# A change to a kernel

A Trainium2 kernel in raw Bass. Each change is traced through the code before it is run; then its result is given, and at the end why.

## The inputs

From the reference program:

~~~python
D_MODEL = 1024
BATCH = 1
SEQ = 256
DEPTH = 2
PLE_DIM = 256
N_NORMS = 6
EPS = 1e-6
D_RNN = 1024
N_RNN_BLOCKS = 16
RNN_BLOCK = D_RNN // N_RNN_BLOCKS
CONV_WIDTH = 4
LRU_C = 8.0
N_DIFF_HEADS = 8
DIFF_HEAD_DIM = 64
DIFF_V_DIM = 2 * DIFF_HEAD_DIM
D_QK = N_DIFF_HEADS * 2 * DIFF_HEAD_DIM
D_ATTN = N_DIFF_HEADS * DIFF_V_DIM
ROPE_THETA = 10000.0
Q_BLOCK = 128
D_FF = 3584
N_EXPERTS = 8
TOP_K = 2
N_DENSE_LAYERS = (DEPTH + 1) // 2
N_MOE_LAYERS = DEPTH // 2
D_IN = 2 * D_RNN + 2 * D_QK + D_ATTN + 2 * D_MODEL
SPLIT_POINTS = (D_RNN, 2 * D_RNN, 2 * D_RNN + D_QK, 2 * D_RNN + 2 * D_QK,
                2 * D_RNN + 2 * D_QK + D_ATTN, 2 * D_RNN + 2 * D_QK + D_ATTN + D_MODEL)
kernel_name = 'hybrid_rglru_diffattn_moe_block'
~~~

The reference program's inputs, by name, type and shape:

~~~text
x: float32 [1, 256, 1024]
p: float32 [2, 1, 256, 256]
positions: int32 [1, 256]
norm_g: float32 [2, 6, 1024]
w_in: float32 [2, 1024, 7168]
conv_w: float32 [2, 4, 1024]
conv_b: float32 [2, 1024]
lru_wa: float32 [2, 16, 64, 64]
lru_ba: float32 [2, 1024]
lru_wx: float32 [2, 16, 64, 64]
lru_bx: float32 [2, 1024]
lru_lam: float32 [2, 1024]
diff_lambda: float32 [2, 4, 64]
subln_g: float32 [2, 128]
w_proj_a: float32 [2, 1024, 1024]
w_proj_b: float32 [2, 1024, 1024]
w_out: float32 [2, 1024, 1024]
ffn_w_gate: float32 [1, 1024, 3584]
ffn_w_up: float32 [1, 1024, 3584]
ffn_w_down: float32 [1, 3584, 1024]
router_w: float32 [1, 1024, 8]
moe_w_gate: float32 [1, 8, 1024, 3584]
moe_w_up: float32 [1, 8, 1024, 3584]
moe_w_down: float32 [1, 8, 3584, 1024]
ple_w_proj: float32 [2, 256, 1024]
ple_w_gate: float32 [2, 1024, 1024]
~~~

## The kernel

This version passes the check below. Parts that the changes do not touch are left out, as marked.

~~~python
import math
from contextlib import ExitStack
import numpy as np
import concourse.bass as bass
from concourse import mybir
ALU = mybir.AluOpType
ACT = mybir.ActivationFunctionType
AX = mybir.AxisListType
F32 = mybir.dt.float32
F32R = mybir.dt.float32r
I32 = mybir.dt.int32
P = 128
D = 1024
# ... lines 14 to 56 left out
def bass_hybrid_rglru_diffattn_moe(nc, x, p, positions, norm_g, w_in, conv_w, conv_b, lru_wa, lru_ba, lru_wx,
# ... lines 58 to 61 left out
    with ctx:
# ... lines 63 to 87 left out
        SPLAM = keep("SPLAM", [P, DEPTH * KT])
        GSUB = keep("GSUB", [P, DEPTH])
# ... lines 90 to 111 left out
        HHL = at("HHL", a0, [P, 2, KT, SEQ], F32R)
        HH, HL = HHL[:, 0], HHL[:, 1]
# ... lines 114 to 131 left out
        Q = at("Q", o_q, [P, KT, SEQ])
        K = at("K", o_q + 8 * KB, [P, KT, SEQ])
        SGB = at("SGB", o_q + 8 * KB, [P, BLK, D])
        V = at("V", o_q + 16 * KB, [P, BLK, D])
        o_sga = o_q + 24 * KB
        SGA = at("SGA", o_sga, [P, BLK, D])
# ... lines 138 to 147 left out
        YBH, YBL = HH, HL
# ... lines 149 to 157 left out
        ZG = (at("ZG0", o_q + 4 * KB, [P, D]), at("ZG1", a1 + 60 * KB, [P, D]), at("ZG2", o_q + 12 * KB, [P, D]),
              at("ZG3", o_q + 4 * KB, [P, D]), at("ZG4", a0 + 52 * KB, [P, D]), at("ZG5", o_q + 12 * KB, [P, D]))
        ZGB = {2: at("ZGB2", o_q + 16 * KB, [P, D]), 5: at("ZGB5", o_sga, [P, D])}
# ... lines 161 to 179 left out
        S = at("S", o_m + 2 * KB, [P, SEQ])
# ... lines 181 to 186 left out
        WNOW = at("WNOW", o_l + 160, [P, 1])
# ... lines 188 to 209 left out
        BZ, DZ, RZ, BX, DX, RC = range(6)
        LAST = STAT[:, 20:21]
        HALVED = STAT[:, 21:23]
# ... lines 213 to 215 left out
        B = [ctx.enter_context(nc.psum_tensor(f"bank{i}", [P, 512], F32)) for i in range(8)]
# ... lines 217 to 295 left out
        s_hf = sem("s_hf")
        s_hh = sem("s_hh")
        s_hl = sem("s_hl")
# ... lines 299 to 344 left out
        m_t = sem("m_t")
        m_th = sem("m_th")
        m_tl = sem("m_tl")
        s_out = sem("s_out")
        def eva(layer, u):
            return 12 * layer + (u + 1 if u < 2 else u - 3)
        def evd(layer, u):
            return 8 * layer + (u - 1 if u < 6 else u - 11)
        def by_tokens(c):
            return c < 2 or 14 <= c < 16 or 20 <= c < 36
        def unit(c, blk):
            return c - c % 2 + blk
        def unit_bank(u):
            return u % 3
        def column_half(c):
            return c // 2 % 2 if c >= 20 else c // 14
        def first_block(layer, c):
            return 10 * layer + (c // 14 if c < 16 else (c - 20) // 2 + 2) + 1
        def rows(w):
            return w.rearrange("(k p) n -> p k n", p=P)
        def straight(bank):
            return bank[:, :].rearrange("p (n a) -> p a n", a=2)
        def by_halves(row):
            return row.rearrange("p (a n) -> p a n", a=2)
        def half(h):
            return slice(512 * h, 512 * h + 512)
        def order(n, b, h):
            return 2 * b + h + 1 if n in (1, 4) else 2 * h + b + 1
        def zcount(n, b, h):
            return 4 * n + order(n, b, h)
        def xcount(n, b, h):
            return 4 * n + 2 * b + h + 1
        def pcount(n, b, h):
# ... lines 378 to 385 stand in the diff
        ROOTS = (0, 2, 4, 5)
        LG, RANK, O1, O2, W1, W2, RK, CNT, TMP = range(9)
        def rt(n):
            return RT[:, n, :, :]
        def rt1(n):
            return RT[:, n, :, 0:1]
        over, count, zero = RT[:, CNT, 0, :], RT[:, CNT, 1, :], RT[:, TMP, 0, :]
        Z_BANK = ((4, 5), (6, 7))
        FIRST_FFN = ((0, 1), (2, 4))
        RING_FFN = ((0, 1), (6, 7), (2, 3))
        M_BANK = ((6, 7), (3, 5))
        PP_BANK = ((0, 4), (1, 5))
        PP_LAST = (5, 0)
        T_BANK = (((4, 6), (5, 7)), ((2, 3), (2, 3)), ((2, 3), (2, 3)), ((6, 7), (2, 3)), ((2, 3), (2, 3)),
                  ((6, 7), (2, 3)))
        TURN_BANK = (3, 7)
        @block.sync
        def _(sp):
            def load(b, jobs, src, k):
                if isinstance(jobs, int) and b + FFN * jobs < RAW:
                    pass
                else:
                    sp.wait_ge(s_lo, 2 * (b - RAW + 1) + 2 * FFN * jobs)
                sp.dma_start(raw[b % RAW][:, :].rearrange("p (k n) -> p k n", k=k), src).then_inc(s_w[b % RAW], 16)
            def mixer(layer):
                b = BASE[layer]
                wi = rows(w_in[layer])
                for c in range(28):
                    if layer == 0 and c == 1:
                        sp.wait_ge(s_ld1, 16 * N_LD1)
                    if layer == 0 and c == 2:
                        sp.dma_start(DL[:, :, :],
                                     diff_lambda.rearrange("l j d -> (l j) d").partition_broadcast(P)).then_inc(s_ld2, 16)
# ... lines 419 to 485 left out
        def _(pool):
# ... lines 487 to 535 left out
            def gain_row(dst, layer, n, s):
                pool.dma_start(dst[:, :], norm_g[layer, n:n + 1].partition_broadcast(P)[:, 0, :]).then_inc(s, 16)
# ... lines 538 to 596 left out
            def chosen():
# ... lines 598 to 600 left out
                link(g.tensor_tensor(rt(W2), rt(O2), rt(O1), ALU.subtract))
# ... lines 602 to 606 left out
            def places():
# ... lines 608 to 612 left out
                link(g.tensor_tensor(shift, count, index, ALU.subtract))
# ... lines 614 to 682 left out
            for b in range(BLK):
                for c, dst in enumerate((FACC, FTWO)):
                    pool.indirect_dma_start(dst[:, b, :], None, y_rows[:, :],
# ... lines 686 to 694 left out
        def _(act):
# ... lines 696 to 702 left out
            def load(dst, src, s):
                act.dma_start(dst, src).then_inc(s, 16)
# ... lines 705 to 713 left out
            def hi(b, jobs=0, parts=range(2)):
                act.wait_ge(s_w[b % RAW], 16 * (b // RAW + 1) + 16 * (FFN // RAW) * jobs)
                for e in parts:
# ... lines 717 to 719 left out
                    nc.scalar.activation(whi[b % SPL][:, r], raw[b % RAW][:, r], ACT.Copy).then_inc(s_hi, 1)
            def gcol(layer, n, t):
                i = (layer * N_NORMS + n) * KT + t
                return V1[:, i:i + 1]
# ... lines 724 to 736 left out
                elif n == 1:
                    if (b, h) == (1, 1):
                        act.wait_ge(s_pe, 2 * (FFN0 + FFN))
                    else:
                        act.wait_ge(s_z, 3 + 2 * b + h)
                    square(B[Z_BANK[b][h]][:, :], ssz(b, h), s_zq)
                else:
                    act.wait_ge(s_zp, pcount(n, b, h))
                    src = FACC if n == 4 else Z[n // 3]
                    square(src[:, b, part(0) if n != 4 and (b, h) == (1, 1) else half(h)], ssz(b, h), s_zq)
            def root_z(n, b):
                act.wait_ge(s_zb, 2 * n + b + 1)
                halved = n in (2, 5) and b == 1
                if halved:
                    act.wait_ge(s_zd, n // 3 + 1)
                else:
                    act.wait_ge(s_zq, zcount(n, b, 1))
                nc.scalar.activation(stat(DZ, b), LAST[:, 0:1] if halved else ssz(b, 1), ACT.Sqrt, bias=stat(BZ, b),
                                     scale=1.0 / D).then_inc(s_zs, 1)
            def square_x(m, b):
                for h in range(2):
                    if m:
                        act.wait_ge(s_xn, xcount(m - 1, b, h))
                    else:
                        act.wait_ge(s_ldx[b], 16)
                    square(X[:, b, half(h)], ssx(b, h), s_xq)
            def root_x(m, b):
                act.wait_ge(s_xb, 2 * m + b + 1)
                act.wait_ge(s_xq, 4 * m + 2 * b + 2)
                nc.scalar.activation(stat(DX, b), ssx(b, 1), ACT.Sqrt, bias=stat(BX, b),
                                     scale=1.0 / D).then_inc(s_xs, 1)
            def gained(m, b, h, dst, s):
                layer, n = m // 3, 2 * (m % 3)
                act.wait_ge(s_tp, tcount(m, b, h))
# ... lines 771 to 779 stand in the diff
                square_x(0, b)
            for b in range(BLK):
                root_x(0, b)
            hi(0)
            act.wait_ge(s_r0, 1)
            act.wait_ge(s_sgn, 4)
            nc.scalar.activation(SIN[:, :], TT[:, 0, :], ACT.Sin, scale=SGN[:, 0:1]).then_inc(s_r1, 1)
            nc.scalar.activation(COS[:, :], TT[:, 1, :], ACT.Sin).then_inc(s_r1, 1)
            act.wait_ge(s_tq, 1)
            nc.scalar.activation(V1[:, :], B[3][:, 0:98], ACT.Copy).then_inc(s_tc, 1)
            nc.scalar.activation(V2[:, :], B[3][:, 128:256], ACT.Copy).then_inc(s_tc, 1)
            act.wait_ge(s_tc, 2)
            high(0, 0, 0)
            high(0, 0, 1)
            hi(1)
            high(0, 1, 0)
            high(0, 1, 1)
            hi(2)
            def constants():
                act.wait_ge(s_c0, 1)
                nc.scalar.activation(SM[:, 0:16], SM[:, 16:32], ACT.Exp).then_inc(s_c1, 1)
                nc.scalar.activation(SM[:, 64:68], SM[:, 68:72], ACT.Exp).then_inc(s_c1, 1)
                for n in range(2):
                    act.wait_ge(s_tq, 2 + n)
                    nc.scalar.activation(PF[:, n, :, :], B[4 + n][:, :].rearrange("p (t s) -> p t s", t=2),
                                         ACT.Copy).then_inc(s_tc, 1)
            tables = [0]
            def table(f):
                if tables[0]:
                    act.wait_ge(s_tb, tables[0])
                tables[0] += 1
                nc.scalar.activation(JUNK[:, :], EPSC[:, :], f).then_inc(s_tb, 1)
            def pair(t, i):
# ... lines 813 to 817 left out
            def by_blocks(dst):
                return dst.rearrange("p t (a n) -> p t a n", a=2)
            def gate_functions(layer, j):
                for t in (2 * j, 2 * j + 1):
                    act.wait_ge(s_gt, KT * layer + t + 1)
                    bank = B[3 if t % 2 == 0 else 7]
                    col = layer * KT + t
                    link(nc.scalar.activation(T2[:, t, :], bank[:, 0:SEQ], ACT.Sigmoid, bias=V2[:, 80 + col:81 + col]))
                    nc.scalar.activation(IG[:, t, :], bank[:, SEQ:], ACT.Sigmoid, bias=V2[:, 96 + col:97 + col])
                    if layer == 0 and t == 0:
                        act.wait_ge(s_c2, 1)
                    nc.scalar.activation(TH[:, t, :], T2[:, t, :], ACT.Tanh,
                                         scale=SPLAM[:, col:col + 1]).then_inc(s_ga, 1)
            def decays(layer, g):
                for t in range(4 * g, 4 * g + 4):
                    col = layer * KT + t
                    ins = nc.scalar.activation(T2[:, t, :], T2[:, t, :], ACT.Exp, scale=SPNEG[:, col:col + 1])
                ins.then_inc(s_al, 1)
            def evict(layer, c, blk):
# ... lines 837 to 842 left out
                if c < 16:
                    act.wait_ge(s_rc, 6 * layer + 2)
                    nc.scalar.activation(by_halves(V[:, blk, half(h)]), src, ACT.Copy,
                                         scale=stat(RC, blk)).then_inc(s_eva, 1)
                else:
# ... lines 848 to 852 left out
                    dst = SGA if c < 24 else SGB
                    nc.scalar.activation(by_halves(dst[:, blk, half(h)]), src, ACT.Tanh,
                                         scale=HALVED[:, blk:blk + 1]).then_inc(s_tg, 1)
            def merged_high(layer, h, blk):
                act.wait_ge(s_mt, 4 * layer + 2 * h + blk + 1)
                nc.scalar.activation(YAH[:, 4 * h:4 * h + 4, P * blk:P * blk + P],
                                     B[M_BANK[h][blk]][:, :].rearrange("p (t s) -> p t s", t=4), ACT.Copy,
                                     scale=0.5).then_inc(s_mh, 1)
            def mixer(layer):
                b = BASE[layer]
                for c in range(MIX - 4):
# ... lines 864 to 868 left out
                    if 0 <= h < HEADS:
# ... lines 870 to 873 left out
                        nc.scalar.activation(WT[:, h % 2, :], B[6][:, 0:384], ACT.Copy).then_inc(s_wc, 1)
                    h = c - 19
                    if 0 <= h < HEADS:
# ... lines 877 to 880 left out
                        nc.scalar.activation(OALL[:, h, :, :], B[7][:, 0:SEQ].rearrange("p (a n) -> p a n", a=2),
                                             ACT.Copy)
# ... lines 883 to 890 left out
                    if 6 <= c < 14:
# ... lines 892 to 895 left out
                        nc.scalar.activation(by_blocks(QT[:, i % 3, :, :]), in_order(c % 3),
                                             ACT.Copy).then_inc(s_eva, 1)
# ... lines 898 to 900 left out
                    elif c == 25:
                        act.wait_ge(s_y, layer + 1)
                        nc.scalar.activation(YAH[:, :, :], GEL[:, :, :], ACT.Copy).then_inc(s_yh, 1)
# ... lines 904 to 912 left out
                    if 0 <= h < HEADS:
# ... lines 914 to 916 left out
                        for m in range(2):
                            nc.scalar.activation(sc[:, P * m:P * m + P], sc[:, P * m:P * m + P], ACT.Exp,
                                                 bias=AMX[:, q, m:m + 1], scale=HD ** -0.5,
                                                 accum_out=ASUM[:, q, m:m + 1])
                        for m in range(2):
                            r = sc[:, SEQ * (m + 1):SEQ * (m + 2)]
                            ins = nc.scalar.activation(r, r, ACT.Exp, bias=AMX[:, q, 2 + m:3 + m], scale=HD ** -0.5,
                                                       accum_out=ASUM[:, q, 2 + m:3 + m])
                        ins.then_inc(s_ex, 1)
                    if c == 27:
                        act.wait_ge(s_oc, HEADS * (layer + 1))
                        nc.scalar.activation(HSD[:, :], HSQ[:, :], ACT.Sqrt, bias=EPSC[:, 0:1],
                                             scale=1.0 / P).then_inc(s_os, 1)
                    if c in (29, 30):
                        g = c - 29
                        act.wait_ge(s_ot, 2 * layer + g + 1)
                        for i in (2 * g, 2 * g + 1):
                            ins = nc.scalar.activation(YBH[:, 2 * i:2 * i + 2, :], bank2(4 + i), ACT.Copy,
                                                       scale=GSUB[:, layer:layer + 1])
# ... lines 936 to 942 left out
            def split_p(layer):
                nc.scalar.activation(PHI[:, :, :], PF[:, layer, :, :], ACT.Copy).then_inc(s_ph, 1)
            def embed(layer, b, h):
# ... lines 946 to 949 left out
                nc.scalar.activation(by_halves(PP[layer][:, b, half(h)]), straight(B[PP_BANK[b][h]]),
                                     ACT.Copy).then_inc(s_pp, 1)
            def gate_part(layer, jobs, q):
# ... lines 953 to 957 left out
                nc.scalar.activation(Z[layer][:, 1, part(q)], B[PP_LAST[q]][:, 0:256], ACT.Sigmoid,
                                     scale=stat(RC, 1)).then_inc(s_pg, 1)
            def gate(layer, jobs, b, h):
# ... lines 961 to 966 left out
                nc.scalar.activation(by_halves(Z[layer][:, b, half(h)]), straight(B[PP_BANK[b][h]]), ACT.Sigmoid,
                                     scale=stat(RC, b)).then_inc(s_pg, 1)
# ... lines 969 to 989 left out
            def dense(s, b, it):
                for n in range(2):
                    nb = b + n + SPL
                    act.wait_ge(s_w[nb % RAW], 16 * (nb // RAW + 1) + 32 * it)
                    for e in range(2):
                        act.wait_ge(s_pe, 2 * (b + n) + e + 1 + 24 * it)
                        r = slice(HC * e, HC * e + HC)
                        nc.scalar.activation(whi[nb % SPL][:, r], raw[nb % RAW][:, r], ACT.Copy).then_inc(s_hi, 1)
# ... lines 998 to 1001 left out
                nc.scalar.activation(FH[:, bass.ds(2 * s, 2), :] if not isinstance(s, int) else pair(FH, s),
                                     FA[:, q, :].rearrange("p (t s) -> p t s", t=2), ACT.Copy).then_inc(f_h, 1)
# ... lines 1004 to 1060 left out
            gained(4, 0, 0, HF, s_hf)
            gained(4, 0, 1, HF, s_hf)
# ... lines 1063 to 1065 left out
            gained(4, 1, 0, HF, s_hf)
            gained(4, 1, 1, HF, s_hf)
# ... lines 1068 to 1074 left out
            def first_high(u):
                act.wait_ge(r_t, u + 1)
                nc.scalar.activation(XGH[:, 4 * u:4 * u + 4, :],
                                     B[TURN_BANK[u]][:, :].rearrange("p (t s) -> p t s", t=4),
                                     ACT.Copy).then_inc(m_gh, 1)
# ... lines 1080 to 1090 left out
            def job(j, last):
                nc.scalar.activation(JUNK[:, :], EPSC[:, :], ACT.Silu)
                for c in range(FFN):
                    if c == FFN - 1:
# ... lines 1095 to 1097 left out
                        for h in range(2):
                            nc.scalar.activation(by_halves(Y[:, half(h)]), straight(B[4 + h]), ACT.Copy,
                                                 scale=WNOW[:, 0:1]).then_inc(m_y, 1)
# ... lines 1101 to 1107 left out
                    if c - 1 in TURN_M:
                        f = TURN_M.index(c - 1)
                        act.wait_ge(m_t, 7 * j + f + 1)
                        nc.scalar.activation(ATH[:, 4 * f:4 * f + 4, :], B[6][:, :].rearrange("p (t s) -> p t s", t=4),
                                             ACT.Copy).then_inc(m_th, 1)
                    if c in TURN_X:
                        u = TURN_X.index(c)
                        act.wait_ge(m_g, 2 * j + u + 1)
                        nc.scalar.activation(XGH[:, 4 * u:4 * u + 4, :],
                                             B[7][:, :].rearrange("p (t s) -> p t s", t=4), ACT.Copy).then_inc(m_gh, 1)
# ... lines 1118 to 1144 left out
            gate_part(1, jobs, 0)
            square_z(5, 0, 1)
            square_z(5, 1, 1)
            gate_part(1, jobs, 1)
            table(ACT.Sqrt)
            root_z(5, 0)
            root_z(5, 1)
        @block.vector
        def _(dve):
            chain = [0]
            def mark(ins):
                chain[0] += 1
                ins.then_inc(s_dc, 1)
                return chain[0]
            def link(ins):
                dve.wait_ge(s_dc, mark(ins))
            v = nc.vector
            def pair(t, i):
                return t[:, 2 * i:2 * i + 2, :]
            def bank2(n):
                return B[n][:, :].rearrange("p (t s) -> p t s", t=2)
            def lo(b, jobs=0):
                for e in range(2):
                    lo_half(b, e, jobs)
            def lo_half(b, e, jobs=0):
                dve.wait_ge(s_hi, 2 * b + e + 1 + 2 * FFN * jobs)
                r = slice(HC * e, HC * e + HC)
                v.tensor_tensor(wlo[b % SPL][:, r], raw[b % RAW][:, r], whi[b % SPL][:, r].bitcast(F32),
                                ALU.subtract).then_inc(s_lo, 1)
            for s, n in ((f_g, 2), (f_a, 2), (m_a, 2), (m_tl, 1)):
                dve.sem_inc(s, n)
            def gcol(layer, n, t):
                i = (layer * N_NORMS + n) * KT + t
# ... lines 1178 to 1191 stand in the diff
            by_power = [0, 0]
            def mean_z(n, b):
                dve.wait_ge(s_zq, zcount(n, b, 0))
                link(v.tensor_scalar(stat(BZ, b), ssz(b, 0), 1.0 / D, EPS, ALU.mult, ALU.add))
                dve.wait_ge(s_zq, zcount(n, b, 1))
                return v.scalar_tensor_tensor(out=stat(BZ, b), in0=ssz(b, 1), scalar=1.0 / D, in1=stat(BZ, b),
                                              op0=ALU.mult, op1=ALU.add)
            def bias_last(n):
                if n == 5:
                    mean_z(n, 1).then_inc(s_zb, 1)
                else:
                    by_power[1] = mark(mean_z(n, 1))
            def mean_last(n):
                dve.wait_ge(s_zd, n // 3 + 1)
                dve.wait_ge(s_dc, by_power[1])
                v.scalar_tensor_tensor(out=stat(BZ, 1), in0=LAST[:, 0:1], scalar=1.0 / D, in1=stat(BZ, 1),
                                       op0=ALU.mult, op1=ALU.add).then_inc(s_zb, 1)
            def mean_x(m, b):
                dve.wait_ge(s_xq, 4 * m + 2 * b + 1)
                link(v.tensor_scalar(stat(BX, b), ssx(b, 0), 1.0 / D, EPS, ALU.mult, ALU.add))
                dve.wait_ge(s_xq, 4 * m + 2 * b + 2)
                v.scalar_tensor_tensor(out=stat(BX, b), in0=ssx(b, 1), scalar=1.0 / D, in1=stat(BX, b), op0=ALU.mult,
                                       op1=ALU.add).then_inc(s_xb, 1)
            def bias_x(m, b):
                dve.wait_ge(s_xq, 4 * m + 2 * b + 1)
                v.tensor_scalar(stat(BX, b), ssx(b, 0), 1.0 / D, EPS, ALU.mult, ALU.add).then_inc(s_xb, 1)
            def inverse_x(m, b):
                dve.wait_ge(s_xs, 2 * ROOTS.index(m) + b + 1)
                v.reciprocal(stat(RC, b), stat(DX, b)).then_inc(s_rc, 1)
            def inverse_row(i, bank):
                dve.wait_ge(s_rt, i)
                link(v.tensor_copy(RINV[:, :], B[bank][:, 0:SEQ]))
            last_g = [[0, 0], [0, 0]]
            def gain_z(n, b, h):
# ... lines 1226 to 1232 left out
                dst = ZGB[n] if b == 1 and n in ZGB else ZG[n]
                if b == 1 and n not in ZGB:
                    dve.wait_ge(s_xn, xcount(n, 0, h))
                last_g[b][h] = mark(v.tensor_tensor(by_halves(dst[:, half(h)]), src, by_halves(GROW[n][:, half(h)]),
# ... lines 1237 to 1250 left out
            def scaled(dst, n):
                src = B[n][:, :].rearrange("p (t n a) -> p t a n", t=2, a=2)
                return v.tensor_tensor(dst.rearrange("p t (a n) -> p t a n", a=2), src,
# ... lines 1254 to 1297 left out
            def rotate(layer, i):
                n = 8 * layer + i
                dst = pair(Q, i) if i < 4 else pair(K, i - 4)
# ... lines 1301 to 1304 left out
                link(v.tensor_tensor(dst, QT[:, i % 3, :, :], cos, ALU.mult))
                v.tensor_tensor(dst, dst, turned, ALU.add).then_inc(s_qr, 1)
# ... lines 1307 to 1337 left out
            def split_heads(layer, g):
                dve.wait_ge(s_ybh, 2 * layer + g + 1)
                for i in (2 * g, 2 * g + 1):
                    ins = v.scalar_tensor_tensor(out=YBL[:, 2 * i:2 * i + 2, :], in0=bank2(4 + i),
                                                 scalar=GSUB[:, layer:layer + 1],
                                                 in1=YBH[:, 2 * i:2 * i + 2, :].bitcast(F32), op0=ALU.mult,
                                                 op1=ALU.subtract)
                ins.then_inc(s_yb, 1)
            def constants():
                dve.wait_ge(s_c1, 2)
                for layer in range(DEPTH):
                    init = 0.8 - 0.6 * math.exp(-0.3 * layer)
                    link(v.tensor_tensor(NLAM[:, layer:layer + 1], SM[:, 65 + 2 * layer:66 + 2 * layer],
                                         SM[:, 64 + 2 * layer:65 + 2 * layer], ALU.subtract))
# ... lines 1352 to 1379 left out
            def merged_low(layer, h, blk):
                dve.wait_ge(s_mh, 4 * layer + 2 * h + blk + 1)
                r = (slice(None), slice(4 * h, 4 * h + 4), slice(P * blk, P * blk + P))
                v.scalar_tensor_tensor(out=YAL[r[0], r[1], r[2]],
                                       in0=B[M_BANK[h][blk]][:, :].rearrange("p (t s) -> p t s", t=4), scalar=0.5,
                                       in1=YAH[r[0], r[1], r[2]].bitcast(F32), op0=ALU.mult,
                                       op1=ALU.subtract).then_inc(s_ml, 1)
            def mixer(layer):
                b = BASE[layer]
                for c in range(MIX - 4):
# ... lines 1390 to 1423 left out
                    if c == 26:
                        dve.wait_ge(s_wt, HEADS * (layer + 1))
                        dve.wait_ge(s_yh, layer + 1)
                        v.tensor_tensor(YAL[:, :, :], GEL[:, :, :], YAH[:, :, :].bitcast(F32),
                                        ALU.subtract).then_inc(s_ya, 1)
# ... lines 1429 to 1450 left out
            def split_p(layer):
                dve.wait_ge(s_ph, layer + 1)
                v.tensor_tensor(PLO[:, :, :], PF[:, layer, :, :], PHI[:, :, :].bitcast(F32),
                                ALU.subtract).then_inc(s_pl, 1)
# ... lines 1455 to 1535 left out
            def dense(s, b, it):
                q = (b - FFN0) // 2 % 2
                fs, fa = (t[:, q, :].rearrange("p (t s) -> p t s", t=2) for t in (FS, FA))
                for n in range(2):
                    nb = b + n + SPL
                    for e in range(2):
                        dve.wait_ge(s_hi, 2 * nb + e + 1 + 24 * it)
                        r = slice(HC * e, HC * e + HC)
                        v.tensor_tensor(wlo[nb % SPL][:, r], raw[nb % RAW][:, r], whi[nb % SPL][:, r].bitcast(F32),
                                        ALU.subtract).then_inc(s_lo, 1)
# ... lines 1546 to 1549 left out
                    else:
                        for t, bank in enumerate(RING_FFN[(b - FFN0 + n) % 3]):
                            out = (FA if n else FS)[:, q, SEQ * t:SEQ * t + SEQ]
                            ins = v.tensor_reduce(out.rearrange("p (a n) -> p a n", a=2),
                                                  B[bank][:, :].rearrange("p (h n a) -> p a n h", h=2, a=2), AX.X,
# ... lines 1555 to 1567 left out
                v.tensor_tensor(FL[:, to, :], fa, FH[:, to, :].bitcast(F32), ALU.subtract).then_inc(f_l, 1)
# ... lines 1569 to 1681 left out
            def first_low(u):
                dve.wait_ge(m_gh, u + 1)
                v.tensor_tensor(XGL[:, 4 * u:4 * u + 4, :],
                                B[TURN_BANK[u]][:, :].rearrange("p (t s) -> p t s", t=4),
                                XGH[:, 4 * u:4 * u + 4, :].bitcast(F32), ALU.subtract).then_inc(m_gl, 1)
# ... lines 1687 to 1692 left out
            def job(j, last):
                for c in range(FFN):
# ... lines 1695 to 1711 left out
                    if c - 1 in TURN_M:
                        f = TURN_M.index(c - 1)
                        dve.wait_ge(m_th, 7 * j + f + 1)
                        v.tensor_tensor(ATL[:, 4 * f:4 * f + 4, :], B[6][:, :].rearrange("p (t s) -> p t s", t=4),
                                        ATH[:, 4 * f:4 * f + 4, :].bitcast(F32), ALU.subtract).then_inc(m_tl, 1)
                    if c in TURN_X:
                        u = TURN_X.index(c)
                        dve.wait_ge(m_gh, 2 * j + 2 + u + 1)
                        v.tensor_tensor(XGL[:, 4 * u:4 * u + 4, :], B[7][:, :].rearrange("p (t s) -> p t s", t=4),
                                        XGH[:, 4 * u:4 * u + 4, :].bitcast(F32), ALU.subtract).then_inc(m_gl, 1)
# ... lines 1722 to 1771 left out
        def _(pe):
# ... lines 1773 to 1775 left out
            def three_turned(dst, w, x, sl_w, sl_x, start, stop):
                wh, wl = w[0][sl_w], w[1][sl_w]
                xh, xl = x[0][sl_x], x[1][sl_x]
                for n, (a, b) in enumerate(((xh, wh), (xh, wl), (xl, wh))):
                    ins = mm(dst, a, turns(b), start=start and n == 0, stop=stop and n == 2, skip_group_check=True)
                return ins
            def three(dst, w, x, sl_w, sl_x, weights_stay, start, stop):
                wh, wl = w[0][sl_w], w[1][sl_w]
                xh, xl = x[0][sl_x], x[1][sl_x]
                if not weights_stay and dst.shape[-1] == 512:
                    return three_turned(dst, w, x, sl_w, sl_x, start, stop)
# ... lines 1787 to 1789 left out
                for n, (a, b) in enumerate(terms):
                    ins = mm(dst, a, b, start=start and n == 0, stop=stop and n == 2, skip_group_check=True)
                return ins
            A = slice(None)
            def wslot(b):
                return whi[b % SPL], wlo[b % SPL]
            def split(b, e, jobs=0, turns=0):
                pe.wait_ge(s_lo, 2 * b + e + 1 + 2 * FFN * jobs + 24 * turns)
            def chunk8(b, x, bank, ready=None, jobs=0, turns=0):
                for k in range(KT):
                    if k % 4 == 0:
                        split(b, k // 4, jobs, turns)
                    if ready:
                        ready(k)
                    for t in range(2):
                        ins = three(B[bank][:, SEQ * t:SEQ * t + SEQ], wslot(b), x,
                                    (A, slice(256 * k + P * t, 256 * k + P * t + P)), (A, k, A), True,
                                    k == 0 and t == 0, k == KT - 1)
                    if k % 4 == 3:
                        ins.then_inc(s_pe, 1)
            def chunk8_joined(b, banks, it):
                for k in range(KT):
                    if k % 4 == 0:
                        split(b, k // 4, 0, it)
                    for t in range(2):
                        cols = slice(256 * k + P * t, 256 * k + P * t + P)
                        mm(B[banks[t]][:, :], whi[b % SPL][:, cols], HHL[:, :, k, :].rearrange("p h (a n) -> p h n a", a=2),
                           start=k == 0, stop=False, skip_group_check=True)
                        ins = mm(B[banks[t]][:, 0:SEQ], wlo[b % SPL][:, cols], turns(HH[:, k, :]), start=False,
                                 stop=k == KT - 1, skip_group_check=True)
                    if k % 4 == 3:
                        ins.then_inc(s_pe, 1)
            def chunk8_first(b, m, bank, jobs=0):
                out = [B[bank][:, SEQ * t:SEQ * t + SEQ] for t in range(2)]
# ... lines 1824 to 1831 stand in the diff
                           skip_group_check=True)
# ... lines 1833 to 1840 stand in the diff
                                 skip_group_check=True)
                    if k % 4 == 3:
                        ins.then_inc(s_pe, 1)
            def tokens8(b, x, blk, k0, bank, release, ready=None, jobs=0, middle=None):
                for k in range(4):
                    if k % 2 == 0:
                        split(b, k // 2, jobs)
                    if ready:
                        ready(k0 + k)
                    ins = three(B[bank][:, :], wslot(b), x, (A, half(k)), (A, k0 + k, slice(P * blk, P * blk + P)),
                                False, k0 + k == 0, k0 + k == KT - 1)
                    if release and k % 2 == 1:
                        ins.then_inc(s_pe, 1)
                    if middle and k == 1:
                        middle()
# ... lines 1856 to 1863 stand in the diff
                       stop=False, skip_group_check=True)
                    mm(B[bank][:, :], HH[:, 4 * h + k, x], turns(wlo[b % SPL][:, half(k)]), start=False, stop=False,
# ... lines 1866 to 1873 stand in the diff
                        ins.then_inc(s_pe, 1)
                return ins
            def turn_x(m, b, h, free=None):
                if m:
                    pe.wait_ge(s_xn, xcount(m - 1, b, h))
# ... lines 1879 to 1887 stand in the diff
                                              IDENT[:, :])
                ins.then_inc(s_tp, 1)
            def idle_work(bank, n):
                for _ in range(n):
                    mm(B[bank][:, 0:SEQ], ONES[:, :], COS[:, :], start=True, stop=True)
            def inverse_row(m, bank):
                pe.wait_ge(s_rc, 2 * m + 2)
                for b in range(BLK):
                    ins = nc.tensor.transpose(B[bank][:, P * b:P * b + P], stat(RC, b).to_broadcast([P, P]),
                                              IDENT[:, :])
                ins.then_inc(s_rt, 1)
            pe.wait_ge(s_pool, 11)
            for b in range(BLK):
                for h in range(2):
                    turn_x(0, b, h)
            pe.wait_ge(s_ld1, 16 * N_LD1)
            nc.tensor.transpose(B[3][:, 0:98], R1[:, :], IDENT[0:98, 0:98])
            nc.tensor.transpose(B[3][:, 128:256], R2[:, :], IDENT[:, :]).then_inc(s_tq, 1)
            for _ in range(30):
                mm(B[0][:, 0:P], ONES[:, :], ONES[:, :], start=True, stop=True)
            def turn_p():
                pe.wait_ge(s_ld2, 16 * N_LD2)
                for layer in range(DEPTH):
                    for k in range(PKT):
                        for b in range(BLK):
                            ins = nc.tensor.transpose(B[4 + layer][:, SEQ * k + P * b:SEQ * k + P * b + P],
                                                      PT[:, BLK * layer + b, P * k:P * k + P], IDENT[:, :])
                    ins.then_inc(s_tq, 1)
            def gate_products(layer, t):
                n = KT * layer + t
                if t % 2 == 0:
                    pe.wait_ge(s_u, 4 * layer + t // 2 + 1)
                if t == 0:
# ... lines 1921 to 1923 left out
                bank = B[3 if t % 2 == 0 else 7]
                for kind in range(2):
                    ins = mm(bank[:, SEQ * kind:SEQ * kind + SEQ], BD[:, kind, t, :], U[:, t, :],
# ... lines 1927 to 1962 left out
                   skip_group_check=True).then_inc(s_o, 1)
            def turn_heads(layer, g):
                pe.wait_ge(s_yf, 2 * layer + g + 1)
                for i in range(8 * g, 8 * g + 8):
                    ins = nc.tensor.transpose(B[4 + i // 4][:, P * (i % 4):P * (i % 4) + P], OALL[:, i // 2, i % 2, :],
                                              IDENT[:, :])
                ins.then_inc(s_ot, 1)
            def evicted(layer, u):
                if u < 2 or 6 <= u < 16:
                    pe.wait_ge(s_eva, eva(layer, u))
                elif u < 20:
                    pe.wait_ge(s_evd, evd(layer, u))
                elif u < 28:
                    pe.wait_ge(s_tg, 8 * layer + u - 19)
                else:
                    pe.wait_ge(s_pv, 8 * layer + u - 27)
            def token_chunk(layer, c):
                x = (HH, HL) if c < 28 else (YAH, YAL) if c < 32 else (YBH, YBL)
                if c == 28:
                    pe.wait_ge(s_ya, layer + 1)
                elif c in (32, 33):
                    pe.wait_ge(s_yb, 2 * layer + c - 31)
                for blk in range(BLK):
                    u = unit(c, blk)
                    if c % 2 == 0:
                        evicted(layer, u - 3)
                    ins = tokens8(BASE[layer] + c, x, blk, 4 * (c % 2), unit_bank(u), blk == 1)
                    if c % 2 == 1 and blk == 0:
                        ins.then_inc(s_b0, 1)
            def values_first(layer):
                b, m = BASE[layer], 3 * layer
                for blk in range(BLK):
                    x = slice(P * blk, P * blk + P)
# ... lines 1996 to 2003 stand in the diff
                                mm(B[blk][:, :], HH[:, 4 * n + k, x], turns(w[(b + n) % SPL][:, half(k)]),
                                   start=n == 0 and k == 0 and w is whi, stop=False, skip_group_check=True)
                            if layer and (blk, n, k) == (0, 1, 1):
# ... lines 2007 to 2014 stand in the diff
                                ins.then_inc(s_pe, 1)
                    if blk == 0:
                        ins.then_inc(s_b0, 1)
            def turn_merged(layer, h, blk):
                pe.wait_ge(s_m, 4 * layer + 2 * h + blk + 1)
                for i in range(4):
                    t = 4 * h + i
                    ins = nc.tensor.transpose(B[M_BANK[h][blk]][:, P * i:P * i + P], SGB[:, blk, P * t:P * t + P],
                                              IDENT[:, :])
                ins.then_inc(s_mt, 1)
            def mixer(layer):
                b = BASE[layer]
                for c in range(MIX - 4):
                    bank = c % 3
                    if c == 0:
                        values_first(layer)
                    elif c >= 2 and by_tokens(c):
                        token_chunk(layer, c)
                    elif c >= 2:
                        if c >= 3:
                            evicted(layer, c - 3)
                        chunk8(b + c, (HH, HL), bank,
                               (lambda k: inverse_row(3 * layer, 3) if k == 4 else None) if c == 2 else None)
                    if c == 1 and layer == 0:
                        turn_p()
                    if 4 <= c < 8:
                        gate_products(layer, 2 * (c - 4))
                        gate_products(layer, 2 * (c - 4) + 1)
                    if c == 7:
                        for k in range(2):
                            nc.tensor.transpose(B[4][:, P * k:P * k + P], X[:, 0, P * k:P * k + P], IDENT[:, :])
                    if 16 <= c < 24:
                        scores(layer, c - 16)
                    if 18 <= c < 26:
                        turn(layer, c - 18)
                    if 19 <= c < 27:
                        values(layer, c - 19)
                    if c in (28, 29):
                        turn_heads(layer, c - 28)
                    if c == 34:
                        turn_merged(layer, 0, 0)
                        turn_merged(layer, 0, 1)
                    if c == 35:
                        turn_merged(layer, 1, 0)
            def merge_out(layer):
                b, m, y = BASE[layer] + 36, 3 * layer + 1, (YAH, YAL)
                pe.wait_ge(s_ml, 4 * layer + 1)
                tokens8(b, y, 0, 0, Z_BANK[0][0], False)
                turn_merged(layer, 1, 1)
                pe.wait_ge(s_ml, 4 * layer + 3)
                tokens8(b + 1, y, 0, 4, Z_BANK[0][0], False).then_inc(s_z, 1)
                tokens8(b, y, 1, 0, Z_BANK[1][0], True)
                pe.wait_ge(s_ml, 4 * layer + 4)
                tokens8(b + 1, y, 1, 4, Z_BANK[1][0], True)
                tokens8(b + 2, y, 0, 0, Z_BANK[0][1], False)
                tokens8(b + 3, y, 0, 4, Z_BANK[0][1], False).then_inc(s_z, 1)
                tokens8(b + 2, y, 1, 0, Z_BANK[1][1], True)
                turn_x(m, 0, 0)
# ... lines 2073 to 2080 stand in the diff
                    ins.then_inc(r_lg, 1)
            def embed(layer):
                b = (PP0, PLEP1)[layer]
                pe.wait_ge(s_pl, layer + 1)
                for blk in range(BLK):
                    for h in range(2):
                        last = (blk, h) == (1, 1)
                        for k in range(PKT):
                            split(b, k)
                            ins = three(B[PP_BANK[blk][h]][:, :], wslot(b), (PHI, PLO),
                                        (A, slice(D * k + 512 * h, D * k + 512 * h + 512)),
                                        (A, k, slice(P * blk, P * blk + P)), False, k == 0, k == PKT - 1)
                            if last:
                                ins.then_inc(s_pe, 1)
                        if not last:
                            ins.then_inc(s_pz, 1)
                        if (blk, h) == (0, 1):
                            turn_x(3 * layer + 1, 1, 0)
                            if layer:
                                turn_x(4, 1, 1)
                                logits(0)
                                logits(1)
                        if (blk, h, layer) == (1, 0, 0):
                            turn_x(1, 1, 1)
            def embed_gates(b, jobs, layer):
                m = 3 * layer + 2
                tokens8_first(b, m, 0, 0, PP_BANK[0][0], False, jobs)
                tokens8_first(b + 1, m, 0, 1, PP_BANK[0][0], False, jobs, lambda: turn_x(m, 1, 0)).then_inc(s_z, 1)
                turn_x(m, 1, 1)
                tokens8_first(b, m, 1, 0, PP_BANK[1][0], True, jobs)
                tokens8_first(b + 1, m, 1, 1, PP_BANK[1][0], True, jobs)
                tokens8(b + 2, (HH, HL), 0, 0, PP_BANK[0][1], False, None, jobs)
                tokens8(b + 3, (HH, HL), 0, 4, PP_BANK[0][1], False, None, jobs).then_inc(s_z, 1)
                for q in range(2):
                    if q:
                        pe.wait_ge(s_pg, 5 * layer + 1)
                    for k in range(KT):
                        if k % 2 == 0:
                            split(b + 2 + k // 4, k % 4 // 2, jobs)
                        ins = three(B[PP_LAST[q]][:, 0:256], wslot(b + 2 + k // 4), (HH, HL),
# ... lines 2121 to 2131 left out
            def dense(s, b, it):
                for n in range(2):
                    if isinstance(s, int):
# ... lines 2135 to 2137 left out
                        else:
                            chunk8(b + n, (HH, HL), FIRST_FFN[s][n], scales if s == 0 else None)
# ... lines 2140 to 2207 left out
            def scatter(i, bank):
                mm(B[bank][:, :], S[:, P * (i // 2):P * (i // 2) + P], Y[:, half(i % 2)], start=True,
# ... lines 2210 to 2216 left out
            with pe.Fori(0, jobs) as j:
                for c in range(FFN):
# ... lines 2219 to 2234 left out
                    elif c < GU:
                        f, part = c // 4, c % 4
                        bank = 2 * (f % 2) + part // 2
                        if part % 2 == 0:
                            pe.wait_ge(m_a if part else m_s, 7 * j + (f + 1 if f else 2))
                        for k in range(4):
# ... lines 2241 to 2243 left out
                            ins = three_turned(B[bank][:, :], wslot(b), (XGH, XGL), (A, slice(512 * k, 512 * k + 512)),
# ... lines 2245 to 2313 left out
~~~

## The check

Each version is built for the chip and then run in the instruction-level simulator with its race detector on. The run must end, and the outputs must be finite and agree with the reference within bounds. A version can fail by a data race, a semaphore race, a deadlock, NaN or inf, wrong values, a read of memory that it has not written, or a refusal by the build. The simulator fills memory that was never written with NaN and refuses most reads of bytes that still belong to an earlier tile.

## Change 1, to the kernel above

~~~diff
--- before.py
+++ after.py
@@ -378,8 +378,8 @@
             return {2: 0, 4: 5, 5: 9}[n] + order(n, b, h)
         def part(q):
             return slice(512 + 256 * q, 768 + 256 * q)
-        def hcount(m, b, h):
-            return 4 * (m if m < 4 else m - 1) + 2 * b + h + 1
+        def hcount(m, b, t):
+            return 16 * (m if m < 4 else m - 1) + 8 * b + t + 1
         def tcount(m, b, h):
             return 4 * m + 2 * b + h + 1
         block = ctx.enter_context(nc.Block())
@@ -771,9 +771,8 @@
                 bank = B[T_BANK[m][b][h]]
                 for i in range(4):
                     t = 4 * h + i
-                    ins = nc.scalar.activation(dst[:, t, P * b:P * b + P], bank[:, P * i:P * i + P], ACT.Copy,
-                                               scale=gcol(layer, n, t))
-                ins.then_inc(s, 1)
+                    nc.scalar.activation(dst[:, t, P * b:P * b + P], bank[:, P * i:P * i + P], ACT.Copy,
+                                         scale=gcol(layer, n, t)).then_inc(s, 1)
             def high(m, b, h):
                 gained(m, b, h, HH, s_hh)
             for b in range(BLK):
@@ -1178,14 +1177,13 @@
                 return V1[:, i:i + 1]
             def rest(m, b, h):
                 layer, n = m // 3, 2 * (m % 3)
-                dve.wait_ge(s_hh, hcount(m, b, h))
                 bank = B[T_BANK[m][b][h]]
                 for i in range(4):
                     t = 4 * h + i
-                    ins = v.scalar_tensor_tensor(out=HL[:, t, P * b:P * b + P], in0=bank[:, P * i:P * i + P],
-                                                 scalar=gcol(layer, n, t), in1=HH[:, t, P * b:P * b + P].bitcast(F32),
-                                                 op0=ALU.mult, op1=ALU.subtract)
-                ins.then_inc(s_hl, 1)
+                    dve.wait_ge(s_hh, hcount(m, b, t))
+                    v.scalar_tensor_tensor(out=HL[:, t, P * b:P * b + P], in0=bank[:, P * i:P * i + P],
+                                           scalar=gcol(layer, n, t), in1=HH[:, t, P * b:P * b + P].bitcast(F32),
+                                           op0=ALU.mult, op1=ALU.subtract).then_inc(s_hl, 1)
             def bias_z(n, b):
                 dve.wait_ge(s_zq, zcount(n, b, 0))
                 v.tensor_scalar(stat(BZ, b), ssz(b, 0), 1.0 / D, EPS, ALU.mult, ALU.add).then_inc(s_zb, 1)
@@ -1824,8 +1822,7 @@
                 for k in range(KT):
                     if k % 4 == 0:
                         split(b, k // 4, jobs)
-                    if k % 4 == 0:
-                        pe.wait_ge(s_hh, hcount(m, 1, k // 4))
+                    pe.wait_ge(s_hh, hcount(m, 1, k))
                     for t in range(2):
                         cols = slice(256 * k + P * t, 256 * k + P * t + P)
                         mm(out[t], whi[b % SPL][:, cols], turns(HH[:, k, :]), start=k == 0 and t == 0, stop=False,
@@ -1833,8 +1830,7 @@
                         mm(out[t], wlo[b % SPL][:, cols], turns(HH[:, k, :]), start=False, stop=False,
                            skip_group_check=True)
                 for k in range(KT):
-                    if k % 4 == 0:
-                        pe.wait_ge(s_hl, hcount(m, 1, k // 4))
+                    pe.wait_ge(s_hl, hcount(m, 1, k))
                     for t in range(2):
                         cols = slice(256 * k + P * t, 256 * k + P * t + P)
                         ins = mm(out[t], whi[b % SPL][:, cols], turns(HL[:, k, :]), start=False, stop=k == KT - 1,
@@ -1856,8 +1852,8 @@
                 return ins
             def tokens8_first(b, m, blk, h, bank, release, jobs, middle=None):
                 x = slice(P * blk, P * blk + P)
-                pe.wait_ge(s_hh, hcount(m, blk, h))
                 for k in range(4):
+                    pe.wait_ge(s_hh, hcount(m, blk, 4 * h + k))
                     if k % 2 == 0:
                         split(b, k // 2, jobs)
                     mm(B[bank][:, :], HH[:, 4 * h + k, x], turns(whi[b % SPL][:, half(k)]), start=k + h == 0,
@@ -1866,8 +1862,8 @@
                        skip_group_check=True)
                     if middle and k == 1:
                         middle()
-                pe.wait_ge(s_hl, hcount(m, blk, h))
                 for k in range(4):
+                    pe.wait_ge(s_hl, hcount(m, blk, 4 * h + k))
                     ins = mm(B[bank][:, :], HL[:, 4 * h + k, x], turns(whi[b % SPL][:, half(k)]), start=False,
                              stop=h == 1 and k == 3, skip_group_check=True)
                     if release and k % 2 == 1:
@@ -1879,9 +1875,9 @@
                 else:
                     pe.wait_ge(s_ldx[b], 16)
                 if m in (1, 2) and b == 1:
-                    pe.wait_ge(s_hl, hcount(m, 0, h))
+                    pe.wait_ge(s_hl, hcount(m, 0, 4 * h + 3))
                 if m == 4 and b == 1:
-                    pe.wait_ge(s_hf, h + 1)
+                    pe.wait_ge(s_hf, 4 * h + 4)
                 for i in range(4):
                     t = 4 * h + i
                     ins = nc.tensor.transpose(B[T_BANK[m][b][h]][:, P * i:P * i + P], X[:, b, P * t:P * t + P],
@@ -1996,8 +1992,8 @@
                     if layer and blk == 0:
                         pe.wait_ge(s_pg, 5 * layer)
                     for n in range(2):
-                        pe.wait_ge(s_hh, hcount(m, blk, n))
                         for k in range(4):
+                            pe.wait_ge(s_hh, hcount(m, blk, 4 * n + k))
                             if k % 2 == 0:
                                 split(b + n, k // 2)
                             for w in (whi, wlo):
@@ -2007,8 +2003,8 @@
                                 turn_x(m, 1, 0)
                                 turn_x(m, 1, 1)
                     for n in range(2):
-                        pe.wait_ge(s_hl, hcount(m, blk, n))
                         for k in range(4):
+                            pe.wait_ge(s_hl, hcount(m, blk, 4 * n + k))
                             ins = mm(B[blk][:, :], HL[:, 4 * n + k, x], turns(whi[(b + n) % SPL][:, half(k)]), start=False,
                                      stop=n == 1 and k == 3, skip_group_check=True)
                             if blk == 1 and k % 2 == 1:
@@ -2073,8 +2069,7 @@
                 tokens8(b + 3, y, 1, 4, Z_BANK[1][1], True, middle=lambda: turn_x(m, 0, 1))
             def logits(b):
                 for k in range(KT):
-                    if k % 4 == 0:
-                        pe.wait_ge(s_hf, 2 * b + k // 4 + 1)
+                    pe.wait_ge(s_hf, 8 * b + k + 1)
                     ins = mm(B[6][:, EXPERTS * b:EXPERTS * b + EXPERTS], HF[:, k, P * b:P * b + P], RW[:, k, :],
                              start=k == 0 and b == 0, stop=k == KT - 1, skip_group_check=True)
                 if b:
~~~

### Trace

1. Hunks in order.
 - `hcount(m, b, t)` becomes 16 per norm, 8 per block, 1 per tile t.
 - `gained`: every ACT copy from `T_BANK[m][b][h]` into HH or HF now increments `s` (s_hh or s_hf).
 - `rest`: DVE waits on s_hh per tile, reads the same bank and HH, writes HL and increments s_hl per tile.
 - `chunk8_first`: PE waits per k on s_hh, then on s_hl.
 - `tokens8_first`: the same per k, with index 4h + k.
 - `turn_x`: bank-reuse waits become `hcount(m, 0, 4 * h + 3)` on s_hl and `4 * h + 4` on s_hf.
 - `values_first`: per-k waits, index 4n + k.
 - `logits`: `s_hf >= 8 * b + k + 1`.
 No shape, buffer or bank moves.

2. Do the s_hh counts match? ACT calls `high(0, 0, 0)`, `(0, 0, 1)`, `(0, 1, 0)`, `(0, 1, 1)`. The first call raises s_hh to 1, 2, 3, 4, the second to 5..8, the third to 9..12 and the fourth to 13..16. hcount(0,0,0) = 1, hcount(0,0,4) = 5, hcount(0,1,7) = 16. For m = 1 the range is 17..32, for m = 3 it is 49..64. For m = 5 the factor is m - 1 = 4, so the range is 65..80; m = 4 goes through s_hf and is skipped in both places. The counts agree, given the b, then h order of the calls, which is printed for m = 0 only.

3. Are the s_hl counts equal? `rest` makes one increment per trip, with t = 4h + i, so a call gives 4 and a norm gives 16. s_hl uses the same hcount. DVE is a strict FIFO by the Trainium skill's page on PSUM, and each increment sits on the producing instruction, which fires at completion. A value t + 1 therefore means tiles 0..t are written.

4. Can two different increments meet one wait? s_hh and s_hf are raised through `gained` on ACT, s_hl in `rest` on DVE. One in-order engine per semaphore leaves a single increment for each value. No second incrementer is printed.

5. PE reads in `chunk8_first`. At k = 0 it waits hcount(m,1,0) = 16m' + 9 and reads `HH[:, 0, :]`, both blocks. Value 9 covers all eight tiles of block 0 and tile 0 of block 1. At k = 3 the value is 12, at k = 7 it is 16. The HL loop runs the same values on s_hl. ACT may be writing `HH[:, 1, 128:256]` while PE reads `HH[:, 0, :]`; these bytes are disjoint.

6. `tokens8_first` with blk = 0, h = 1, k = 2 waits tile 6, value 7, and reads `HH[:, 6, 0:128]`: covered. In `embed_gates` the later `tokens8(b + 2, ...)` has no wait of its own, but the preceding `tokens8_first(b + 1, m, 1, 1, ...)` already waited both semaphores up to tile 7 of block 1. `values_first` with n = 1, k = 3 waits tile 7. Its middle `turn_x(m, 1, 0)` for m = 3 uses bank 2, apart from block 0's banks 6 and 7.

7. Is a transposition bank overwritten too early? For m = 1, T_BANK is (2, 3) for both blocks. `turn_x(1, 1, 0)` writes bank 2 after s_hl reaches hcount(1,0,3) = 20, which is the fourth DVE read of bank 2. `turn_x(1, 1, 1)` waits 24. Each such DVE read had waited on its own ACT read, so ACT is finished as well. For m = 4 the s_hf values are 4 and 8, the last ACT reads of banks 2 and 3. This hazard is closed.

8. `logits(0)` at k = 0 waits 1 and at k = 7 waits 8; `logits(1)` at k = 7 waits 16. The four `gained(4, ...)` calls give 16 increments. This matches.

9. PSUM access between ACT and DVE inside one bank. Before, `dve.wait_ge(s_hh, hcount(m, b, h))` was met only by the increment on the fourth ACT copy, so ACT had left the bank before DVE read it. Now take m = 0, b = 0, h = 0, bank 4. ACT finishes `bank[:, 0:128]` and s_hh becomes 1. DVE passes hcount(0,0,0) = 1 and starts `in0=bank[:, 0:128]`. ACT meanwhile starts `bank[:, 128:256]`, the next instruction in its loop, with no wait on DVE. Both are in bank 4 on all 128 partitions.

10. Do disjoint columns or read-only access save it? The Trainium skill's page on PSUM says no: any two different engines on one bank and quadrant at once collide, ScalarE read with VectorE read included, also for disjoint columns, and colliding reads mostly return wrong data. The guard must be per bank and quadrant. Does any line order ACT's second copy against DVE's first read? `gained` has only the initial wait on s_tp; the loop after it holds four activations and no wait. None does.

11. Could the overlap be missed by timing? DVE wakes exactly when ACT's next copy is due, and the pattern repeats for i = 0, 1, 2 in this half. Only if DVE were busy until the fourth copy ended would this half escape, and nothing forces that. Once DVE is released, HH and HL bytes themselves remain ordered by steps 2 and 3; the conflict is only in the bank.

12. Does surrounding code keep banks apart on purpose? `first_low` waits m_gh after the whole bank copy, `merged_low` waits s_mh, and `PP_LAST = (5, 0)` gives two quarter outputs two separate banks. The removed per-half wait was the same kind of guard. The skill does not say whether the simulator's detector flags read against read, which leaves some room for a pass.

13. Operands are unchanged in dtype, shape and engine, and no space is added. Waits on these three semaphores in omitted lines cannot be judged. Weighing: the counts close everywhere, no wait cycle appears, and the one fault is the unordered ACT and DVE access to a T_BANK bank, met first at the first halves of norm 0. The forecast is a race report for a PSUM bank conflict; should reads alone not be flagged, the version would pass.

Verdict before the run: it fails with a data race (chance of passing: 33 in 100).

### Result

The version failed with a data race.

~~~text
PsumBankConflict: PSUM bank conflict (core 0): DVE READ(bank4) and the earlier Activation READ(bank4) both use PSUM bank 4, partitions 0-31, and nothing orders them: the earlier instruction is Activation instruction #23 and engine DVE is only synchronized with Activation instructions through #20.
Prior Instruction I-1800 : ACT Activation out=[dt.float32r@HHL_91_set+768:[[4096, 128], [1, 128]]] in=[dt.float32@bank4_set+384:[[512, 128], [1, 128]], 0, dt.float32@V1_71_set+3:[[98, 128], [1, 1]], 0] func=ActivationFunctionType.Copy  update:S[s_hh]++1
Current Instruction I-4394 : DVE TensorScalarPtr wait:S[s_hh]>=1 out=[dt.float32r@HHL_91_set+2048:[[4096, 128], [1, 128]]] in=[dt.float32@bank4_set:[[512, 128], [1, 128]], dt.float32@V1_71_set:[[98, 128], [1, 1]], dt.float32@HHL_91_set:[[4096, 128], [1, 128]]] op0=AluOpType.mult reverse0=False op1=AluOpType.subtract reverse1=False apply_transpose=False is_tensor_scalar_addr=False is_scalar_tensor_tensor=True is_tensor_tensor_scan=False negate_second_output=False  update:S[s_hl]++1
~~~

## Trying a fix

Step 9 found this fault. In bank4, DVE I-4394 waits only for `s_hh>=1`, which orders it behind Activation #20. Activation #23, I-1800, reads the fourth tile at `bank4_set+384`, so nothing orders that read against DVE's. The wait in `rest` must cover the whole half.

~~~diff
--- before.py
+++ after.py
@@ -1179,7 +1179,7 @@
                 layer, n = m // 3, 2 * (m % 3)
                 bank = B[T_BANK[m][b][h]]
+                dve.wait_ge(s_hh, hcount(m, b, 4 * h + 3))
                 for i in range(4):
                     t = 4 * h + i
-                    dve.wait_ge(s_hh, hcount(m, b, t))
                     v.scalar_tensor_tensor(out=HL[:, t, P * b:P * b + P], in0=bank[:, P * i:P * i + P],
                                            scalar=gcol(layer, n, t), in1=HH[:, t, P * b:P * b + P].bitcast(F32),
~~~

The value `hcount(m, b, 4 * h + 3)` is reached only by ACT's fourth copy of the half, so every ACT read of that bank precedes DVE's first. ACT has no wait on DVE inside the half, hence no cycle. PE keeps its waits per tile on `s_hh`, `s_hl` and `s_hf`, and bank reuse still waits for DVE's fourth read. The remaining risk is a left-out line that still counts by halves; it weighs little against counts that close wherever printed. Chance of passing: 90 in 100.

The patched version passed the check.

The run confirms that the patched version passes the check; it was not run on a chip. The patch cures the fault, because DVE now reads the bank only after ACT's fourth copy of the half. It gives up DVE's overlap with ACT inside a half, so that one wait is per half again. PE's waits per tile and the increments per tile stay. The printed lines show no other place to mend.

## Why change 1 failed

The rule goes by bank and quadrant, not by address: two engines on one PSUM bank and quadrant at once collide, ScalarE read against VectorE read included, at disjoint columns too, and colliding reads mostly return wrong data. The Trainium skill's page on PSUM states it. Before the change, one increment per half, on ACT's fourth copy, kept DVE out of the bank until ACT had left it. On silicon the results would be at risk wherever the two reads overlap in time (not run).

The trace in hindsight. Steps 9 and 10 decided it, and both hold: the per-half wait was gone, the first ACT copy met the new one, and no wait stood between the four activations.

Step 9 illustrated the clash with the second copy. The message names the fourth, which is unordered by the same argument.

The doubt in steps 12 and 13, whether read against read is flagged, is settled: it is. The timing question in step 11 does not matter to this report, which rests on missing order: it names ACT's fourth copy as the earlier read, so a DVE that came only after that copy would not have escaped the check, as step 11 allowed. Step 2 extended the call order past the printed m = 0 calls as an assumption; the patched version passed with those counts.

To carry over. When a completion signal that covered a whole PSUM bank is split into per-tile signals, check that each access of one engine to that bank is still ordered, in one direction or the other, against each access of the other engine in the same 32-partition quadrant, even if both only read and their columns are disjoint.
